# A change to a kernel

A Trainium2 kernel in raw Bass. Each change is traced through the code before it is run; then its result is given, and at the end why.

## The inputs

From the reference program:

~~~python
D_MODEL = 1024
BATCH = 1
SEQ = 256
DEPTH = 1
N_MEM = 256
SC_WIDTH = D_MODEL
SC_KERNEL = 3
CF_WIDTH = D_MODEL
CF_KERNEL = 31
XA_HEADS = 4
XA_HEAD_DIM = D_MODEL // XA_HEADS
PEER_HEADS = 8
PEER_NKEYS = 128
PEER_TOPK = 16
PEER_QDIM = 256
PEER_HALF = PEER_QDIM // 2
PEER_EXPERTS = PEER_NKEYS * PEER_NKEYS
PEER_CHUNK = 128
IN_COLS = 3 * SC_WIDTH + 2 * CF_WIDTH + 2 * D_MODEL
EPS = 1e-6
N_HEADS_A = 8
N_KV_A = 2
HEAD_DIM_A = 64
WINDOW = 128
BLOCK = 128
N_HEADS_B = 8
QK_NOPE = 64
QK_ROPE = 32
V_DIM_B = 64
Q_LORA = 256
KV_LORA = 128
ROPE_THETA = 10000.0
D_FF = 4 * D_MODEL
WIDTH_A = N_HEADS_A * HEAD_DIM_A
WIDTH_B = N_HEADS_B * V_DIM_B
KV_WIDTH_A = N_KV_A * HEAD_DIM_A
Q_HEAD_B = QK_NOPE + QK_ROPE
KV_HEAD_B = QK_NOPE + V_DIM_B
SPLITS = (D_MODEL, D_MODEL, WIDTH_A, KV_WIDTH_A, KV_WIDTH_A, Q_LORA, KV_LORA, QK_ROPE)
D_IN = int(sum(SPLITS))
SPLIT_IDX = tuple(int(i) for i in np.cumsum(SPLITS)[:-1])
_drawn_inputs = setup_inputs
def setup_inputs(seed=0):
    out = dict(first_inputs(seed))
    for name, value in second_inputs(seed + 1).items():
        if name != "x":
            out[name + "_2"] = value
    return out
def setup_inputs(seed=0):
    import zlib
    import numpy as np
    out = dict(_drawn_inputs(seed))
    spreads = {}
    factors = {'cf_b_pw1': 2.769,
     'cf_ln_g': 2.745,
     'cf_ln_b': 2.704,
     'norm_xa_g': 5.932,
     'norm_mem_g': 4.809,
     'q_a_norm_2': 7.439,
     'kv_a_norm_2': 4.657,
     'post_norm_mix_2': 3.743,
     'pre_norm_mlp_2': 12.825,
     'post_norm_mlp_2': 16.539,
     'sinks_2': 5.993}
    for name, (base, spread) in spreads.items():
        noise = np.random.default_rng([zlib.crc32(name.encode()), seed]).standard_normal(out[name].shape)
        drawn = base * np.exp(spread * noise) if base else spread * noise
        out[name] = __import__('jax').numpy.asarray(drawn.astype(out[name].dtype))
    for name, factor in factors.items():
        out[name] = (out[name] * factor).astype(out[name].dtype)
    return out
~~~

## The kernel

This version passes the check below. Parts that the changes do not touch are left out, as marked.

~~~python
from contextlib import ExitStack
import concourse.bass as bass
from concourse import mybir
F32, F32R, BF16 = mybir.dt.float32, mybir.dt.float32r, mybir.dt.bfloat16
I32, U32 = mybir.dt.int32, mybir.dt.uint32
ALU = mybir.AluOpType
ACT = mybir.ActivationFunctionType
AX = mybir.AxisListType.X
P = 128
SEQ = 256
D = 1024
DT = D // P
NC = SEQ // P
EPS = 1e-6
SCK, CFK = 3, 31
XH, XHD = 4, 256
PH, NKEYS, TOPK = 8, 128, 16
HA, HDA, KVA = 8, 64, 2
HB, NOPE, ROPE = 8, 64, 32
QHB, KVHB = NOPE + ROPE, 128
FF = 4096
RING, SLOT = 3, 2048
LEAD = 2
PAIRS = PH // 2
# ... lines 25 to 30 stand in the diff
C2 = 0.0019350051879882812
C3 = TWO_PI - C1 - C2
PI_IN = 3.1415925
HALF_PI = 1.5707963267948966
ROUND = 12582912.0
LOWEST = -3.0e38
# ... lines 37 to 41 left out
VEC_AT, NVEC = {}, 0
# ... lines 43 to 46 left out
CONST_AT, NCONST = {}, 0
# ... lines 48 to 50 left out
def plan():
    p = []
    def add(weight, blocks, name, per, engine, first=0):
        for n, b in enumerate(blocks):
            p.append((weight, b, [(name, first + n * per + j) for j in range(per)], engine))
    def other(name, n, engine, first=0):
        p.append((None, 0, [(name, first + i) for i in range(n)], engine))
# ... lines 58 to 70 left out
    add("w_mix_out", range(4), "mix", 2, "dve")
    add("w_q", range(4), "q", 2, "dve")
    other("xpv", XH, "dve")
    add("w_xo", range(4), "xo", 2, "dve")
    for pair in range(PAIRS):
        add("w_peer_q", [2 * pair, 2 * pair + 1], "pq", 2, "act", 4 * pair)
# ... lines 77 to 83 stand in the diff
    add("w_in_2", [8, 9], "qa", 2, "act")
    p.append(("w_kv_b_2", 0, [("kn", i) for i in range(HB)] + [("vb", i) for i in range(4)], "act"))
    other("krot", 1, "dve")
    p.append(("w_q_b_2", 0, [("qb", i) for i in range(HB)], "act"))
    for i in range(HA + HB + 3):
        if i >= 3:
            other(("apv", "bpv")[(i - 3) // HA], 1, "dve", (i - 3) % HA)
# ... lines 91 to 97 left out
    for half in range(2):
# ... lines 99 to 101 left out
PLAN = plan()
LOADS = [(weight, b) for weight, b, _, _ in PLAN if weight]
LOAD_AT = {key: i for i, key in enumerate(LOADS)}
# ... lines 105 to 107 left out
LOAD_OF = {tile: LOAD_AT[weight, b] for weight, b, tiles, _ in PLAN if weight for tile in tiles}
FREE_ORDER = []
_seen = {"act": 0, "dve": 0}
for _, _, _e in TILES:
    _seen[_e] += 1
    FREE_ORDER.append((_e, _seen[_e]))
BEFORE_GATHERS = LOAD_OF["pq", 15]
BEFORE_ATTENTION = LOAD_OF["ga", 0] + LEAD - 1
# ... lines 116 to 131 stand in the diff
NORMED = {}
_n = 0
for _name, _k in NORMS:
    if _name not in ("ln_mean", "xa", "mlp"):
        _n += _k
        NORMED[_name] = _n
SPLITS = {"h1": (8, 0, 0, None), "mem": (8, 1, 0, None), "sc": (8, 0, 0, ("gcf", 7)), "pw": (8, 1, 0, ("k", 7)),
          "merge": (8, 0, 0, ("sc", 7)), "xa": (8, 1, 0, ("pw", 7)), "o": (8, 0, 0, ("mix", 7)),
# ... lines 140 to 151 left out
def split_count(name, k):
    return SPLIT_ENDS[name] - SPLITS[name][0] + k + 1
UNITS = [("x", h) for h in range(XH)] + [("a", h) for h in range(HA)] + [("b", h) for h in range(HB)]
# ... lines 155 to 157 left out
def two_blocks(nc, T):
    ctx = ExitStack()
    with ctx:
        def sem(name):
            return ctx.enter_context(nc.semaphore(name))
        def sb(name, words, dt=F32):
            return ctx.enter_context(nc.sbuf_tensor(name, [P, words], dt))
        W = DT * SEQ
        CFW, CXW = CFK - 1 + SEQ, SCK - 1 + SEQ
# ... lines 167 to 169 left out
        x_res = sb("x_res", W)
        h_norm = sb("h_norm", W)
        squares = sb("squares", W)
        zeros = sb("zeros", P)
        mean_d = sb("mean_d", P)
        mean_q = sb("mean_q", P)
        mean_kv = sb("mean_kv", P)
        rstd = sb("rstd", SEQ)
# ... lines 178 to 183 stand in the diff
        sin_t = sb("sin_t", SEQ)
        cos_t = sb("cos_t", SEQ)
        turns = sb("turns", SEQ)
        probs = sb("probs", 2 * U2)
        probs_t = squares[:, 0:2 * U2]
        pos_i = probs[:, 0:SEQ].bitcast(I32)
        row_max = sb("row_max", 2 * NC)
        neg_max = sb("neg_max", 2 * NC)
        row_sum = sb("row_sum", 2 * NC)
        sink_e = sb("sink_e", 2 * NC)
# ... lines 194 to 204 left out
        (rows_early, scores, q_peer, cand, top_v, top_i, top_f, fin_v, fin_i, part_i, part_f, pick, expert, gates,
         gsum, stage, pre, gel, weight) = shared(
# ... lines 207 to 210 left out
            ("pre", 2 * TOPK, F32), ("gel", TOPK, F32), ("weight", 2 * TOPK, F32))
        x_hi = [sb("x_hi_a", W, F32R), x_hi_b]
        x_lo = [sb("x_lo_a", W, F32R), x_lo_b]
        (sig, cf_in, cx_in, c_buf, cf_acc, gate_sc, gate_cf) = shared(
            ("sig", W, F32),
            ("cf_in", DT * CFW, F32),
            ("cx_in", DT * CXW, F32),
            ("c_buf", W, F32),
# ... lines 219 to 228 stand in the diff
        late_places += [3 * RING, 3 * RING + 1]
        def expert_rows(k):
            if k < ROWS_EARLY:
                return rows_early[:, k * 2 * D:(k + 1) * 2 * D]
            at = late_places[k - ROWS_EARLY]
            return rows_late[:, at * 2 * D:(at + 1) * 2 * D]
        (gate_a, gate_b, q_a, k_a, v_a, c_q, c_kv, k_r, q_b, k_b, v_b, o_a) = shared(
            ("gate_a", W, F32), ("gate_b", W, F32), ("q_a", 4 * SEQ, F32), ("k_a", KVA * SEQ, F32),
            ("v_a", NC * P, F32), ("c_q", 2 * SEQ, F32), ("c_kv", SEQ, F32), ("k_r", SEQ, F32),
            ("q_b", HB * SEQ, F32), ("k_b", HB * SEQ, F32), ("v_b", NC * D, F32), ("o_a", 4 * SEQ, F32))
        alibi = squares[:, 2 * U2:]
        o_b = q_a
        (hid_hi, hid_lo, hid) = shared(("hid_hi", FH * SEQ, F32R), ("hid_lo", FH * SEQ, F32R), ("hid", 4 * SEQ, F32))
        x_hi.append(hid_hi)
        x_lo.append(hid_lo)
# ... lines 244 to 250 stand in the diff
            at = VEC_AT[name] + i
            return vec[:, at:at + n]
        def k_of(name, lo=0, hi=None):
            at = CONST_AT[name]
            n = dict(CONSTS)[name]
            return const[:, at + lo:at + (n if hi is None else hi)]
        ident = k_of("ident")
        def ct(buf, i, width=SEQ):
            return buf[:, i * width:(i + 1) * width]
        def acc(name, i, width=SEQ):
            return ACC[TILE_AT[name, i] % 4][:, 0:width]
        raw_landed = [sem(f"raw_landed{i}") for i in range(RING)]
        w_hi_ready = sem("w_hi_ready")
        w_lo_ready = {"dve": sem("w_lo_by_dve"), "pool": sem("w_lo_by_pool")}
        x_hi_ready = sem("x_hi_ready")
        x_lo_ready = sem("x_lo_ready")
# ... lines 267 to 274 left out
        filled = sem("filled")
        acc_ready = sem("acc_ready")
# ... lines 277 to 283 left out
        dve_step = sem("dve_step")
# ... lines 285 to 306 left out
        rows_landed = [sem(f"rows_landed{i}") for i in range(TOPK)]
        slot_seen = sem("slot_seen")
        dotted = sem("dotted")
        rows_free = sem("rows_free")
        gelu_done = sem("gelu_done")
# ... lines 312 to 318 stand in the diff
            key = id(s)
            counts[key] = counts.get(key, 0) + n
            return s, counts[key]
        def wait_drained(eng, name, i):
            engine, n = FREE_ORDER[TILE_AT[name, i]]
            eng.wait_ge(acc_freed[engine], n)
        def wait_tile(eng, name, i):
            eng.wait_ge(acc_ready, TILE_AT[name, i] + 1)
# ... lines 327 to 329 left out
        def w_lo_split(eng, api, i):
            eng.wait_ge(w_hi_ready, i + 1)
            if i >= RING:
                eng.wait_ge(acc_ready, LAST_TILE[i - RING] + 1)
            api.tensor_tensor(ring(w_lo, i), ring(raw, i), ring(w_hi, i).bitcast(F32),
                              ALU.subtract).then_inc(w_lo_ready[LO_BY[i][0]], 1)
        block = ctx.enter_context(nc.Block())
        @block.sync
        def _(sp):
            sp.dma_start(x_res[:].rearrange("p (t s) -> p t s", t=DT),
                         T["x_t"].rearrange("(t p) s -> p t s", p=P)).then_inc(x_landed, 16)
            def load(i):
                name, b = LOADS[i]
                if i >= RING:
                    engine, n = LO_BY[i - RING]
                    sp.wait_ge(w_lo_ready[engine], n)
                sp.dma_start(ring(raw, i), T[name][b]).then_inc(raw_landed[i % RING], 16)
            sp.dma_start(vec[:], T["vecs"]).then_inc(vec_landed, 16)
            load(0)
            load(1)
            sp.dma_start(const[:], T["consts"]).then_inc(const_landed, 16)
            sp.dma_start(mem_raw.rearrange("p (t s) -> p t s", t=DT),
                         T["mem_t"].rearrange("(t p) s -> p t s", p=P)).then_inc(mem_landed, 16)
            sp.dma_start(pos_i, T["positions_2"].to_broadcast([P, SEQ])).then_inc(pos_landed, 16)
            sp.dma_start(pos_ci[:], T["positions_col"]).then_inc(pos_landed, 16)
# ... lines 355 to 361 stand in the diff
            for half in range(2):
                tiles = slice(half * DT // 2, (half + 1) * DT // 2)
                sp.wait_ge(residual_added, DT + tiles.stop)
                sp.dma_start(T["out_t"].rearrange("(t p) s -> p t s", p=P)[:, tiles],
                             x_res[:].rearrange("p (t s) -> p t s", t=DT)[:, tiles]).then_inc(out_stored, 16)
            sp.wait_ge(out_stored, 32)
        @block.gpsimd
        def _(pool):
            g = nc.gpsimd
            g.memset(mean_d[:], 1.0 / D).then_inc(filled, 1)
            g.memset(mean_q[:], 1.0 / 256).then_inc(filled, 1)
            g.memset(mean_kv[:], 1.0 / 128).then_inc(filled, 1)
# ... lines 374 to 379 stand in the diff
                while n_lo[0] <= min(last, len(LOADS) - 1):
                    if LO_BY[n_lo[0]][0] == "pool":
                        w_lo_split(pool, g, n_lo[0])
                    n_lo[0] += 1
            subtract_to(BEFORE_GATHERS)
            def gathers(head, stage_at, first=False):
                if not first:
                    g.tensor_copy(stage_at, expert[:, bass.ds(head * TOPK, TOPK)]).then_inc(staged, 1)
                    pool.wait_ge(staged, head)
                for k in range(TOPK):
                    if first:
# ... lines 391 to 394 left out
                        elif k >= ROWS_EARLY + RING and (k - ROWS_EARLY - RING) % 2 == 0:
                            step = min((k - ROWS_EARLY - RING) // 2, RING - 1)
                            pool.wait_ge(acc_ready, LAST_TILE[BEFORE_GATHERS - RING + 1 + step] + 1)
                    else:
                        pool.wait_ge(rows_free, head * TOPK + (k + 1 - TOPK + DIAGS))
                        pool.sem_inc(slot_seen, 1)
                    g.indirect_dma_start(out=expert_rows(k), out_offset=None, in_=T["peer_uv"],
                                         in_offset=bass.IndirectOffsetOnAxis(ap=stage_at[:, k:k + 1], axis=0),
                                         ).then_inc(rows_landed[k], 16)
            pool.wait_ge(experts_known, 1)
            gathers(0, expert, first=True)
            gathers(1, stages[1])
            with pool.Fori(1, NC * PAIRS) as p:
# ... lines 408 to 414 stand in the diff
                _, h = UNITS[u]
                subtract_to(BEFORE_ATTENTION + (u - XH) // 2)
                if u >= XH + 2:
                    pool.wait_ge(s_front, u - 1)
                g.tensor_scalar(ct(alibi, u % 2, U2), dist[:], -float(2.0 ** (-(h + 1.0) * 8.0 / HA)), None,
                                ALU.mult).then_inc(alibi_scaled, 1)
# ... lines 421 to 424 left out
        def _(pe):
            tile = [0]
            def open_tile(name, i):
                t = tile[0]
                assert TILE_AT[name, i] == t, (name, i, t)
                if t >= 4:
                    engine, n = FREE_ORDER[t - 4]
                    pe.wait_ge(acc_freed[engine], n)
                tile[0] += 1
                return ACC[t % 4]
# ... lines 435 to 439 left out
            def halves(x, k, cols=slice(0, SEQ)):
                _, pair, first, _ = SPLITS[x]
                pe.wait_ge(x_lo_ready, split_count(x, k))
# ... lines 443 to 448 left out
            def linear(name, which, wname, b, x, kt, cols, lo=0, rows=P, first_k=0, after=None):
                w = slot(wname, b)
                for j, i in enumerate(which):
                    out = open_tile(name, i)
                    for k in range(kt):
                        at = k * cols + lo + j * P
                        mm = three(out[0:rows, 0:SEQ], [half[:, at:at + rows] for half in w],
# ... lines 456 to 462 left out
            def stat(name, ready, src=squares, ones=mean_d, only=None):
                n = NORM_AT[name]
                kt = NORMS[n][1]
                for k in range(kt) if only is None else only:
# ... lines 467 to 471 left out
                    mm = nc.tensor.matmul(STAT[:, 0:SEQ], ones[:], ct(src, k), start=(k == 0), stop=(k == kt - 1))
                    if k == kt - 1:
                        mm.then_inc(stat_ready, 1)
            def stat_sq(name, ones=mean_d, only=None):
                stat(name, lambda k: pe.wait_ge(squared, square_count(name, k)), squares, ones, only)
# ... lines 477 to 483 left out
            def attention(units, beside=lambda i: None):
                units = list(units)
                for i in range(len(units) + 3):
                    if i < len(units):
# ... lines 488 to 493 left out
                        for c in range(NC):
                            out, q = ct(SCORE[u % 2], c), slice(c * P, (c + 1) * P)
                            if kind == "x":
                                for k in range(2):
                                    mm = nc.tensor.matmul(out, ct(q_x, 2 * h + k)[:, q], ct(k_mem, 2 * h + k),
                                                          start=(k == 0), stop=(k == 1))
                            elif kind == "a":
                                r = slice(HDA * (h % 2), HDA * (h % 2) + HDA)
                                mm = nc.tensor.matmul(out, ct(q_a, h // 2)[r, q], ct(k_a, h // 4)[r, :],
                                                      start=True, stop=True)
                            else:
                                mm = nc.tensor.matmul(out, ct(q_b, h)[0:QHB, q], ct(k_b, h)[0:QHB, :],
                                                      start=True, stop=True)
                        mm.then_inc(s_ready, 1)
                    if 2 <= i < len(units) + 2:
# ... lines 509 to 512 left out
                        for m in range(2):
                            for c in range(NC):
                                mm = nc.tensor.transpose(ct(TRANS[u % 2], m * NC + c, P),
                                                         ct(probs, u % 2, U2)[:, c * SEQ + m * P:c * SEQ + (m + 1) * P], ident)
                        mm.then_inc(pt_ready, 1)
                    if i >= 3:
# ... lines 519 to 531 left out
                        for dst, values, row, at, width in parts:
                            for m in range(2):
                                mm = nc.tensor.matmul(dst, values[:, m * row + at:m * row + at + width], ct(pt, m),
# ... lines 535 to 550 left out
            for b in range(4):
                w = slot("w_kv", 4 + b)
                for c in range(NC):
                    out = open_tile("v", NC * b + c)
                    for k in range(DT):
                        mm = three(out[:, 0:256], halves("mem", k, slice(c * P, (c + 1) * P)),
# ... lines 557 to 571 left out
            for pair in range(PAIRS):
# ... lines 573 to 576 left out
                wait_drained(pe, "pq", 4 * pair + 3)
                for c in range(NC):
                    out = open_tile("score", NC * pair + c)
                    for j in range(4):
                        mm = nc.tensor.matmul(out[:, j * P:(j + 1) * P], ct(q_peer, (4 * pair + j) % 8)[:, c * P:(c + 1) * P],
                                              subkeys[:, (j % 2) * NKEYS:(j % 2 + 1) * NKEYS], start=True, stop=True)
                    mm.then_inc(acc_ready, 1)
                for n in range(4 if pair == 0 else 0):
                    c, half = divmod(n, 2)
                    out = open_tile("htok", n)
                    for j in range(4):
                        mm = nc.tensor.transpose(out[:, j * P:(j + 1) * P],
                                                 ct(h_norm, 4 * half + j)[:, c * P:(c + 1) * P], ident)
                    mm.then_inc(acc_ready, 1)
            def bracket(c, start):
                for half in range(2):
# ... lines 593 to 628 stand in the diff
                out = open_tile("va", c)
                for k in range(DT):
                    mm = three(out[:, 0:P], halves("h2", k, slice(c * P, (c + 1) * P)),
                               [half[:, k * 256 + P:(k + 1) * 256] for half in w], k == 0, k == DT - 1)
                mm.then_inc(acc_ready, 1)
            linear("ckv", range(1), "w_in_2_tail", 0, "h2", DT, P + ROPE)
            linear("kr", range(1), "w_in_2_tail", 0, "h2", DT, P + ROPE, lo=P, rows=ROPE)
            linear("cq", range(2), "w_in_2", 11, "h2", DT, 256)
# ... lines 637 to 641 left out
            for h in range(HB):
                out = open_tile("kn", h)
                three(out[0:NOPE, 0:SEQ], [half[:, h * KVHB:h * KVHB + NOPE] for half in w], halves("kv", 0),
                      True, True).then_inc(acc_ready, 1)
            for c in range(NC):
                for part in range(2):
                    out = open_tile("vb", 2 * c + part)
                    three(out[:, :], halves("kv", 0, slice(c * P, (c + 1) * P)),
                          [half[:, part * 512:(part + 1) * 512] for half in w], True, True).then_inc(acc_ready, 1)
# ... lines 651 to 653 left out
            nc.tensor.matmul(out[0:QHB, 0:SEQ], rot, k_r[NOPE:QHB, :], start=True, stop=True).then_inc(acc_ready, 1)
            w = slot("w_q_b_2", 0)
            for h in range(HB):
                out = open_tile("qb", h)
                for k in range(2):
                    at = k * HB * QHB + h * QHB
                    mm = three(out[0:QHB, 0:SEQ], [half[:, at:at + QHB] for half in w], halves("q", k), k == 0, k == 1)
# ... lines 661 to 688 left out
        def _(act):
            s = nc.scalar
            def square(name, ready, src):
                for k in range(dict(NORMS)[name]):
                    square_tile(name, k, ready, src)
# ... lines 694 to 698 left out
            def split_hi(x, k, ready, src, **scale):
                _, pair, first, reader = SPLITS[x]
# ... lines 701 to 704 left out
            def split_all(x, ready, src, at=0):
                for k in range(SPLITS[x][0]):
                    split_hi(x, k, ready, ct(src, at + k))
            n_hi = [0]
            def ahead(name, i):
                if (name, i) in LOAD_OF:
                    at = LOAD_OF[name, i]
                    round_to(min(at + LEAD, BEFORE_GATHERS) if at <= BEFORE_GATHERS else at + LEAD)
            def round_to(last):
                while n_hi[0] <= min(last, len(LOADS) - 1):
                    i = n_hi[0]
                    act.wait_ge(raw_landed[i % RING], 16 * (i // RING + 1))
                    if i >= RING:
                        act.wait_ge(acc_ready, LAST_TILE[i - RING] + 1)
                    s.activation(ring(w_hi, i), ring(raw, i), ACT.Copy).then_inc(w_hi_ready, 1)
                    n_hi[0] += 1
            def normed_tile(norm_name):
                first = NORMED[norm_name] - dict(NORMS)[norm_name]
                return lambda k: act.wait_ge(normed, first + k + 1)
            def drained_tile(name, of=lambda k: k):
                return lambda k: wait_drained(act, name, of(k))
            def root(name):
                act.wait_ge(stat_ready, NORM_AT[name] + 1)
                n = ROOTS.index(name)
                if n:
                    if ROOTS[n - 1] in SCALED:
                        wait_drained(act, {"xa": "q", "mlp": "up"}[ROOTS[n - 1]], 0)
                    else:
                        act.wait_ge(normed, NORMED[ROOTS[n - 1]])
                s.activation(root_buf[:], STAT[:, 0:SEQ], ACT.Sqrt, bias=eps[:, 0:1]).then_inc(rooted, 1)
            def drain(name, i, out, func=ACT.Copy, width=SEQ, bias=None, rows=slice(0, P)):
# ... lines 736 to 738 left out
                s.activation(out, acc(name, i, width)[rows, :], func, **more).then_inc(acc_freed["act"], 1)
            def softmax(units, beside=lambda i: None):
                units = list(units)
                for i in range(len(units) + 1):
                    if i < len(units):
# ... lines 744 to 748 left out
                        for c in range(NC):
                            at = NC * (u % 2) + c
# ... lines 751 to 755 left out
                            s.activation(p_c, src, ACT.Exp, bias=neg_max[:, at:at + 1], scale=scale,
                                         accum_out=row_sum[:, at:at + 1]).then_inc(s_exp, 1)
                            if kind == "a":
                                s.activation(sink_e[:, at:at + 1], v("sinks_2", h), ACT.Exp,
                                             bias=neg_max[:, at:at + 1]).then_inc(s_sink, 1)
                    beside(i)
                    if i >= 1:
                        u = units[i - 1]
                        act.wait_ge(pt_ready, u + 1)
                        if u >= 2 and u - 2 >= units[0]:
                            kind2, h2 = UNITS[u - 2]
                            wait_tile(act, PV_TILES[kind2], h2)
# ... lines 768 to 774 stand in the diff
            round_to(1)
            for b in range(4):
                for i in range(2 * b, 2 * b + 2):
                    drain("g", i, ct(sig, i), ACT.Sigmoid, bias=v("cf_b_pw1", 8 + i))
                ahead("a", 2 * b)
                if b == 0:
                    act.wait_ge(mem_landed, 16)
                    square("mem", lambda k: None, mem_raw)
# ... lines 783 to 785 left out
                    split_all("mem", normed_tile("mem"), mem_raw)
# ... lines 787 to 798 left out
            for b in range(4):
                for c in range(NC):
                    i = NC * b + c
                    drain("v", i, v_mem[:, c * D + b * 256:c * D + (b + 1) * 256], width=256)
                    split_hi("sc", i, drained_tile("b"), ct(c_buf, i))
# ... lines 804 to 811 left out
                normed_tile("ln_var")(i)
# ... lines 813 to 822 left out
            for i in range(8):
                ahead("mix", i)
                square_tile("xa", i, drained_tile("mix"), x_res)
# ... lines 826 to 830 left out
            split_all("o", drained_tile("xpv", lambda k: k // 2), o_x)
            for i in range(8):
                ahead("xo", i)
                square_tile("peer", i, drained_tile("xo"), x_res)
            root("peer")
            split_all("peer", normed_tile("peer"), h_norm)
            def exp_gates(p):
                act.wait_ge(gates_in, p + 1)
                at = gates[:, bass.ds(p * K2, K2)]
                s.activation(at, at, ACT.Exp).then_inc(gates_exp, 1)
            for pair in range(PAIRS):
                for i in range(4 * pair, 4 * pair + 4):
                    drain("pq", i, ct(q_peer, i % 8))
                for c in range(NC):
                    drain("score", NC * pair + c, ct(scores, c * PAIRS + pair, 512), width=512)
                for i in range(4 if pair == 0 else 0):
# ... lines 847 to 875 stand in the diff
                for half in range(2):
                    ins = s.activation(ct(k_a, kv)[half * HDA:(half + 1) * HDA, :],
                                       acc("ka", 0)[kv * HDA:(kv + 1) * HDA, :], ACT.Copy)
                    if kv == KVA - 1 and half == 1:
                        ins.then_inc(acc_freed["act"], 1)
# ... lines 881 to 884 left out
            s.activation(k_r[NOPE:QHB, :], acc("kr", 0)[0:ROPE, :], ACT.Copy).then_inc(acc_freed["act"], 1)
            square("kv_a", drained_tile("ckv"), c_kv)
# ... lines 887 to 889 left out
            square("q_a", drained_tile("cq"), c_q)
            split_all("kv", normed_tile("kv_a"), c_kv)
            for i in range(2):
                drain("qa", i, ct(q_a, i))
            root("q_a")
            split_all("q", normed_tile("q_a"), c_q)
            for i in range(2, 4):
                drain("qa", i, ct(q_a, i))
            for h in range(HB):
                ahead("kn", h)
                wait_tile(act, "kn", h)
                s.activation(ct(k_b, h)[0:NOPE, :], acc("kn", h)[0:NOPE, :], ACT.Copy).then_inc(acc_freed["act"], 1)
# ... lines 902 to 921 left out
            for name, gate in (("ga", gate_a), ("gb", gate_b)):
                wait_drained(act, name, DT - 1)
                for half in range(2):
                    at = ct(gate, half, 4 * SEQ)
# ... lines 926 to 934 left out
                square_tile("post_mix", i, drained_tile("wo"), h_norm)
# ... lines 936 to 939 left out
                square_tile("mlp", i, lambda k: None, x_res)
# ... lines 941 to 950 left out
                        square_tile("post_mlp", i, drained_tile("down", lambda k: 8 + k), h_norm)
            root("post_mlp")
        @block.vector
        def _(dve):
            w_ = nc.vector
            def link(ins, s=None):
                dve.wait_ge(*done(ins, dve_step if s is None else s))
# ... lines 958 to 960 left out
            def norm(name, src, gain, dst, by=None):
                rstd_of(name, by)
                for i in range(NORMS[NORM_AT[name]][1]):
                    tok = done(w_.scalar_tensor_tensor(out=ct(dst, i), in0=ct(src, i), scalar=v(gain, i),
                                                       in1=rstd[:] if by is None else by,
                                                       op0=ALU.mult, op1=ALU.mult), normed)
                dve.wait_ge(*tok)
            def split_lo(x, k, src, gain=None):
                _, pair, first, reader = SPLITS[x]
# ... lines 970 to 973 left out
                if gain is None:
                    ins = w_.tensor_tensor(out, src, hi, ALU.subtract)
                else:
                    ins = w_.scalar_tensor_tensor(out=out, in0=src, scalar=v(gain, k), in1=hi,
                                                  op0=ALU.mult, op1=ALU.subtract)
                ins.then_inc(x_lo_ready, 1)
            def split_all(x, src):
                for k in range(SPLITS[x][0]):
                    split_lo(x, k, ct(src, k))
            def norm_split(name, src, gain, dst, x):
                rstd_of(name)
                k = NORMS[NORM_AT[name]][1]
                for i in range(k + 1):
                    if i < k:
                        done(w_.scalar_tensor_tensor(out=ct(dst, i), in0=ct(src, i), scalar=v(gain, i),
                                                     in1=rstd[:], op0=ALU.mult, op1=ALU.mult), normed)
                    if i:
                        split_lo(x, i - 1, ct(dst, i - 1))
# ... lines 992 to 996 left out
            def subtract_to(last):
                while n_lo[0] <= min(last, len(LOADS) - 1):
                    if LO_BY[n_lo[0]][0] == "dve":
                        w_lo_split(dve, w_, n_lo[0])
                    n_lo[0] += 1
            def freed(ins):
                return done(ins, acc_freed["dve"])
# ... lines 1004 to 1045 left out
            def conformer_taps():
                for pair in range(4):
                    last = {}
                    for k in range(CFK):
                        for i in (2 * pair, 2 * pair + 1):
# ... lines 1051 to 1055 left out
                            else:
                                dve.wait_ge(*last[i])
                                ins = w_.scalar_tensor_tensor(out=ct(cf_acc, i) if k == CFK - 1 else sums, in0=src,
# ... lines 1059 to 1205 left out
            def top16(rows, step):
# ... lines 1207 to 1211 left out
                last = [None] * len(rows)
# ... lines 1213 to 1231 left out
            def choose(p):
# ... lines 1233 to 1261 left out
                w_.tensor_copy(expert[:, bass.ds(p * K2, K2)], part_f[:]).then_inc(experts_known, 1)
                fv = fin_v[:].rearrange("p (h k) -> p h k", h=2)
                gp = gates[:, bass.ds(p * K2, K2)].rearrange("p (h k) -> p h k", h=2)
                w_.tensor_tensor(gp, fv, fv[:, :, 0:1].to_broadcast([P, 2, TOPK]), ALU.subtract).then_inc(gates_in, 1)
# ... lines 1266 to 1280 left out
            for i in range(0, 8, 2):
                ahead("pq", i)
            wait_drained(dve, "score", 0)
            for _ in choose(0):
                pass
# ... lines 1286 to 1338 stand in the diff
            norm_split("kv_a", c_kv, "kv_a_norm_2", c_kv, "kv")
            ahead("qa", 0)
            norm_split("q_a", c_q, "q_a_norm_2", c_q, "q")
            ahead("qa", 2)
            ahead("kn", 0)
            def rotate(name, i, raw_rows):
                wait_tile(dve, name, i)
                link(w_.tensor_tensor(turns[r, :], acc(name, i)[r, :], sin_t[r, :], ALU.mult))
                link(w_.tensor_tensor(raw_rows, raw_rows, cos_t[r, :], ALU.mult))
                dve.wait_ge(*freed(w_.tensor_tensor(raw_rows, raw_rows, turns[r, :], ALU.add)))
# ... lines 1349 to 1381 left out
            def post_norm(name, gain, scaled_for=None):
                rstd_of(name)
                for i in range(DT + 1):
                    if i < DT:
                        tok = done(w_.scalar_tensor_tensor(out=ct(h_norm, i), in0=ct(h_norm, i), scalar=v(gain, i),
# ... lines 1387 to 1393 left out
                    last = tok
# ... lines 1395 to 1437 left out
    half = ROPE // 2
# ... lines 1439 to 1476 left out
    arrays["w_in_2"] = host_tiles(one["w_in_2"][:, :whole], 256)
# ... lines 1478 to 1485 left out
~~~

## The check

Each version is built for the chip and then run in the instruction-level simulator with its race detector on. The run must end, and the outputs must be finite and agree with the reference within bounds. A version can fail by a data race, a semaphore race, a deadlock, NaN or inf, wrong values, a read of memory that it has not written, or a refusal by the build. The simulator fills memory that was never written with NaN and refuses most reads of bytes that still belong to an earlier tile.

## Change 1, to the kernel above

~~~diff
--- before.py
+++ after.py
@@ -25,6 +25,7 @@
 ROWS_EARLY, ROWS_LATE = 5, 11
 GROUP = 4
 DIAGS = 8
+LAST_GROUPS = ((0, 4), (4, 8), (8, 12), (12, 14), (14, 15), (15, 16))
 FH = FF // P // 2
 TWO_PI = 6.283185307179586
 C1 = 6.28125
@@ -77,7 +78,6 @@
         other("score", NC, "act", NC * pair)
         if pair == 0:
             other("htok", 4, "act")
-    other("yt", 4, "dve")
     p.append(("w_in_2", 10, [("ka", 0), ("va", 0), ("va", 1)], "act"))
     p.append(("w_in_2_tail", 0, [("ckv", 0), ("kr", 0)], "act"))
     add("w_in_2", [11], "cq", 2, "act")
@@ -116,16 +116,16 @@
 DVE_BUSY = ([("w_in", b) for b in (*range(12), *range(20, 28))]
             + [("w_kv", b) for b in range(4, 8)] + [("cf_w_pw2", b) for b in range(2)]
             + [("w_peer_q", b) for b in range(2, 6)]
-            + [("w_in_2", b) for b in range(2, 8)])
-LATE_QUERIES = range(LOAD_OF["pq", 12], BEFORE_GATHERS + 1)
+            + [("w_in_2", b) for b in (2, 3, 4, 5, 6, 7, 11)])
+BY_DVE = range(LOAD_OF["pq", 12], BEFORE_GATHERS + 3)
 LO_BY = []
 _seen = {"dve": 0, "pool": 0}
 for _i in range(len(LOADS)):
-    _e = "pool" if _i % 3 == 2 and _i not in LATE_QUERIES or LOADS[_i] in DVE_BUSY else "dve"
+    _e = "pool" if _i % 3 == 2 and _i not in BY_DVE or LOADS[_i] in DVE_BUSY else "dve"
     _seen[_e] += 1
     LO_BY.append((_e, _seen[_e]))
-NORMS = [("mix", 8), ("mem", 8), ("ln_mean", 8), ("ln_var", 8), ("xa", 8), ("peer", 8), ("final", 8),
-         ("mix2", 8), ("kv_a", 1), ("q_a", 2), ("post_mix", 8), ("mlp", 8), ("post_mlp", 8)]
+NORMS = [("mix", 8), ("mem", 8), ("ln_mean", 8), ("ln_var", 8), ("xa", 8), ("peer", 8),
+         ("kv_a", 1), ("q_a", 2), ("post_mix", 8), ("mlp", 8), ("post_mlp", 8)]
 SQUARES = [(name, k) for name, k in NORMS if name != "ln_mean"]
 ROOTS = [name for name, _ in NORMS if name != "ln_mean"]
 NORM_AT = {name: i for i, (name, _) in enumerate(NORMS)}
@@ -178,6 +178,9 @@
         root_buf = sb("root_buf", SEQ)
         eps = sb("eps", 1)
         pos_row = sb("pos_row", SEQ)
+        eps_squared = sb("eps_squared", 1)
+        gain_h = sb("gain_h", DT)
+        gain_square = sb("gain_square", DT)
         pos_ci = sb("pos_ci", NC, I32)
         pos_col = sb("pos_col", NC)
         dist = sb("dist", NC * SEQ)
@@ -219,10 +222,20 @@
             ("cf_acc", W, F32), ("gate_sc", W, F32), ("gate_cf", W, F32))
         k_mem, v_mem, q_x, o_x, mem_raw = cf_in[:, 0:W], cx_in[:, 0:NC * D], c_buf, sig, cf_acc
         h_tok = squares
-        y_tok, diag = h_norm[:, 0:D], h_norm[:, D:D + DIAGS * P]
+        square_gains, diag = h_norm[:, 0:D], h_norm[:, D:D + DIAGS * P]
         onehot = probs[:].bitcast(BF16)[:, 0:2 * TOPK * TOPK]
         top_work = [turns, root_buf]
         stages = [stage[:, i * TOPK:(i + 1) * TOPK] for i in range(2)]
+        def x_half(c, half):
+            return x_res[:].rearrange("p (t s) -> p t s", t=DT)[:, 4 * half:4 * half + 4, c * P:(c + 1) * P]
+        def x_piece(c, k):
+            return x_res[:, k * SEQ + c * P:k * SEQ + (c + 1) * P]
+        def h_piece(c, k):
+            return squares[:, c * D + k * P:c * D + (k + 1) * P]
+        def h_tile(k):
+            return squares[:].rearrange("p (c t s) -> p t c s", c=NC, t=DT)[:, k]
+        def by_chunk(tile):
+            return tile.rearrange("p (c s) -> p c s", c=NC)
         late_places = list(range(RING))
         for load in range(BEFORE_GATHERS - RING + 1, BEFORE_GATHERS + 1):
             late_places += [RING + load % RING, 2 * RING + load % RING]
@@ -244,7 +257,8 @@
         psum = [ctx.enter_context(nc.psum_tensor(f"bank{i}", [P, 512], F32)) for i in range(8)]
         ACC = psum[0:4]
         STAT, SCORE, TRANS = psum[4], psum[5:7], (psum[7], psum[4])
-        Y_ACC = [psum[5:7], (psum[7], psum[4])]
+        Y_ACC = [psum[5:7], (psum[4], psum[7])]
+        H_STAT, X_STAT = psum[5], psum[6]
         TAP_ACC = psum[5:7]
         SHORT_ACC, RSTD_PS = psum[7][:, 0:SEQ], psum[7][:, SEQ:2 * SEQ]
         def v(name, i=0, n=1):
@@ -312,7 +326,13 @@
         weight_ready = sem("weight_ready")
         diag_ready = sem("diag_ready")
         y_ready = sem("y_ready")
-        y_copied = sem("y_copied")
+        y_added = sem("y_added")
+        x_squared = sem("x_squared")
+        gains_spread = sem("gains_spread")
+        x_stat = sem("x_stat")
+        x_rooted = sem("x_rooted")
+        h_ready = sem("h_ready")
+        residual_scaled = sem("residual_scaled")
         counts = {}
         def done(ins, s, n=1):
             ins.then_inc(s, n)
@@ -355,7 +375,6 @@
             sp.dma_start(subkeys[:].rearrange("p (a n) -> p a n", a=2), T["subkeys_t"].rearrange("a c n -> c a n")).then_inc(subkeys_landed, 16)
             for i in range(2, BEFORE_GATHERS + 1):
                 load(i)
-            sp.wait_ge(dotted, NC * PH * TOPK)
             sp.wait_ge(rows_free, NC * PH * TOPK - TOPK + DIAGS + ROWS_EARLY + RING)
             for i in range(BEFORE_GATHERS + 1, len(LOADS)):
                 load(i)
@@ -374,6 +393,7 @@
             g.memset(zeros[:], 0.0).then_inc(filled, 1)
             g.memset(cf_in[:].rearrange("p (t s) -> p t s", t=DT)[:, :, 0:CFK - 1], 0.0).then_inc(filled, 1)
             g.memset(cx_in[:].rearrange("p (t s) -> p t s", t=DT)[:, :, 0:SCK - 1], 0.0).then_inc(filled, 1)
+            g.memset(eps_squared[:], EPS * EPS).then_inc(filled, 1)
             g.memset(eps[:], EPS).then_inc(filled, 1)
             n_lo = [0]
             def subtract_to(last):
@@ -408,7 +428,7 @@
                 pool.wait_ge(experts_known, p + 1)
                 gathers(p * 2, stages[0])
                 gathers(p * 2 + 1, stages[1])
-            pool.wait_ge(y_ready, NC)
+            pool.wait_ge(x_lo_ready, split_count("h2", DT - 1))
             subtract_to(BEFORE_ATTENTION)
             wait_tile(pool, "ka", 0)
             for u in range(XH, XH + HA):
@@ -593,36 +613,40 @@
                     mm = nc.tensor.matmul(Y_ACC[c][half][:, :], zeros[:], const[:, 0:512],
                                           start=start, stop=not start)
                 return mm
-            def add_rows(c, j):
+            def add_rows(c, j, last=False):
                 for k in range(TOPK):
                     pe.wait_ge(diag_ready, j * TOPK + (k + 1))
-                    for half in range(2):
-                        mm = nc.tensor.matmul(Y_ACC[c][half][:, :], ct(diag, k % DIAGS, P),
-                                              expert_rows(k)[:, D + half * 512:D + (half + 1) * 512],
-                                              start=False, stop=False)
-                    mm.then_inc(rows_free, 1)
-            def y_to_channels(c):
-                pe.wait_ge(y_copied, 2 * c + 2)
-                for half in range(2):
-                    out = open_tile("yt", 2 * c + half)
-                    for j in range(4):
-                        at = (4 * half + j) * P
-                        mm = nc.tensor.transpose(out[:, j * P:(j + 1) * P], y_tok[:, at:at + P], ident)
-                    mm.then_inc(acc_ready, 1)
+                    for t in range(DT):
+                        mm = nc.tensor.matmul(ct(Y_ACC[c][t // 4], t % 4, P),
+                                              expert_rows(k)[:, D + t * P:D + (t + 1) * P], ct(diag, k % DIAGS, P),
+                                              start=False, stop=last and k == TOPK - 1 and t % 4 == 3)
+                        if last and k == TOPK - 1 and t == DT // 2 - 1:
+                            mm.then_inc(y_ready, 1)
+                    mm.then_inc(y_ready if last and k == TOPK - 1 else rows_free, 1)
+            def x_stats(c):
+                pe.wait_ge(gains_spread, DT)
+                for k in range(DT):
+                    pe.wait_ge(x_squared, 2 * c + 1 + k // 4)
+                    mm = nc.tensor.matmul(H_STAT[:, 0:P], ct(square_gains, k, P), h_piece(c, k),
+                                          start=(k == 0), stop=(k == DT - 1))
+                mm.then_inc(x_stat, 1)
+                for k in range(DT):
+                    mm = nc.tensor.matmul(X_STAT[:, 0:P], mean_d[:], h_piece(c, k), start=(k == 0), stop=(k == DT - 1))
+                mm.then_inc(x_stat, 1)
             pe.sem_inc(rows_free, DIAGS)
             bracket(0, True)
             with pe.Fori(0, PH) as j:
                 add_rows(0, j)
-            bracket(0, False).then_inc(y_ready, 1)
+            bracket(0, False).then_inc(y_ready, 2)
             bracket(1, True)
             add_rows(1, PH)
-            y_to_channels(0)
-            with pe.Fori(PH + 1, 2 * PH) as j:
+            add_rows(1, PH + 1)
+            x_stats(0)
+            with pe.Fori(PH + 2, 2 * PH - 1) as j:
                 add_rows(1, j)
-            bracket(1, False).then_inc(y_ready, 1)
-            y_to_channels(1)
-            stat_sq("final")
-            stat_sq("mix2")
+            add_rows(1, 2 * PH - 1, last=True)
+            pe.wait_ge(x_rooted, 2)
+            x_stats(1)
             linear("ka", range(1), "w_in_2", 10, "h2", DT, 256)
             w = slot("w_in_2", 10)
             for c in range(NC):
@@ -768,7 +792,7 @@
                         s.activation(ct(probs_t, u % 2, U2), TRANS[u % 2][:, :], ACT.Copy).then_inc(pt_copied, 1)
             act.wait_ge(x_landed, 16)
             square("mix", lambda k: None, x_res)
-            act.wait_ge(filled, 7)
+            act.wait_ge(filled, 8)
             round_to(0)
             root("mix")
             split_all("h1", normed_tile("mix"), h_norm)
@@ -847,29 +871,54 @@
                     drain("htok", i, h_tok[:, i * 512:(i + 1) * 512], width=512)
                 if pair == PAIRS - 2:
                     exp_gates(0)
-            def head(g_, side):
-                for q in range(TOPK // GROUP):
-                    at = side * TOPK + q * GROUP
-                    act.wait_ge(dotted, g_ * TOPK + (q + 1) * GROUP)
-                    s.activation(gel[:, q * GROUP:(q + 1) * GROUP], pre[:, at:at + GROUP], ACT.Gelu).then_inc(gelu_done, 1)
+            def head(g_, side, groups=None):
+                for q, (lo, hi) in enumerate(groups or [(at, at + GROUP) for at in range(0, TOPK, GROUP)]):
+                    act.wait_ge(dotted, g_ * TOPK + hi)
+                    s.activation(gel[:, lo:hi], pre[:, side * TOPK + lo:side * TOPK + hi], ACT.Gelu).then_inc(gelu_done, 1)
                     act.wait_ge(weight_ready, g_ * (TOPK // GROUP) + (q + 1))
-                    for k in range(q * GROUP, (q + 1) * GROUP):
+                    for k in range(lo, hi):
                         act.wait_ge(rows_free, g_ * TOPK + (k + 1))
                         s.activation(ct(diag, k % DIAGS, P), ident, ACT.Copy,
                                      scale=weight[:, side * TOPK + k:side * TOPK + k + 1]).then_inc(diag_ready, 1)
-            with act.Fori(0, NC * PAIRS - 1) as p:
+                    if groups and q in (2, 3):
+                        act.wait_ge(rows_free, g_ * TOPK + DIAGS + ROWS_EARLY + RING + 2 * (q - 2) + 1)
+                        round_to(BEFORE_GATHERS + q - 1)
+            def square_x(c):
+                for half in range(2):
+                    act.wait_ge(y_added, 2 * c + half + 1)
+                    s.activation(squares[:, c * D + half * 512:c * D + (half + 1) * 512].rearrange("p (t s) -> p t s", t=4),
+                                 x_half(c, half), ACT.Square).then_inc(x_squared, 1)
+            def root_of_h(c):
+                act.wait_ge(x_stat, 2 * c + 1)
+                if c:
+                    act.wait_ge(residual_scaled, DT)
+                s.activation(pos_row[:, 0:P], H_STAT[:, 0:P], ACT.Sqrt, bias=eps_squared[:, 0:1]).then_inc(x_rooted, 1)
+            def root_of_x(c):
+                act.wait_ge(x_stat, 2 * c + 2)
+                s.activation(pos_row[:, P:2 * P], X_STAT[:, 0:P], ACT.Sqrt, bias=eps[:, 0:1]).then_inc(x_rooted, 1)
+            with act.Fori(0, PAIRS) as p:
+                head(p * 2, 0)
+                exp_gates(p + 1)
+                head(p * 2 + 1, 1)
+            head(PH, 0)
+            exp_gates(PAIRS + 1)
+            square_x(0)
+            head(PH + 1, 1)
+            root_of_h(0)
+            root_of_x(0)
+            with act.Fori(PAIRS + 1, NC * PAIRS - 1) as p:
                 head(p * 2, 0)
                 exp_gates(p + 1)
                 head(p * 2 + 1, 1)
             head(NC * PH - 2, 0)
-            head(NC * PH - 1, 1)
-            square("final", drained_tile("yt", lambda k: 2 + k // 4), x_res)
-            root("final")
-            act.wait_ge(y_ready, NC)
-            round_to(BEFORE_GATHERS + 2)
-            square("mix2", normed_tile("final"), x_res)
-            root("mix2")
-            split_all("h2", normed_tile("mix2"), h_norm)
+            head(NC * PH - 1, 1, LAST_GROUPS)
+            s.activation(sink_e[:, 0:1], eps[:, 0:1], ACT.Sqrt)
+            square_x(1)
+            root_of_h(1)
+            for k in range(DT):
+                act.wait_ge(h_ready, DT + k + 1)
+                s.activation(by_chunk(ct(x_hi[0], k)), h_tile(k), ACT.Copy).then_inc(x_hi_ready, 1)
+            root_of_x(1)
             ahead("ka", 0)
             wait_tile(act, "ka", 0)
             for kv in range(KVA):
@@ -1286,53 +1335,94 @@
             for i in range(8, 16, 2):
                 ahead("pq", i)
             wait_drained(dve, "htok", 3)
-            def products(g_, c, side, pieces=()):
+            def products(g_, c, side, pieces=(), last=False):
                 pieces = iter(pieces)
-                def weigh(q):
-                    at = side * TOPK + q * GROUP
+                def weigh(q, lo, hi):
                     dve.wait_ge(gelu_done, g_ * (TOPK // GROUP) + (q + 1))
-                    w_.tensor_tensor(weight[:, at:at + GROUP], gel[:, q * GROUP:(q + 1) * GROUP],
-                                     gates[:, bass.ds(g_ * TOPK + q * GROUP, GROUP)], ALU.mult).then_inc(weight_ready, 1)
+                    w_.tensor_tensor(weight[:, side * TOPK + lo:side * TOPK + hi], gel[:, lo:hi],
+                                     gates[:, bass.ds(g_ * TOPK + lo, hi - lo)], ALU.mult).then_inc(weight_ready, 1)
                 for k in range(TOPK):
                     dve.wait_ge(rows_landed[k], g_ * 16 + 16)
                     row = expert_rows(k)[:, 0:D]
                     w_.scalar_tensor_tensor(out=row, in0=row, scalar=1.0, in1=h_tok[:, c * D:(c + 1) * D],
                                             op0=ALU.mult, op1=ALU.mult,
                                             accum_out=pre[:, side * TOPK + k:side * TOPK + k + 1]).then_inc(dotted, 1)
+                    if last:
+                        for q, (lo, hi) in enumerate(LAST_GROUPS):
+                            if k == hi - 1:
+                                weigh(q, lo, hi)
+                                if q == 3:
+                                    dve.wait_ge(rows_free, g_ * TOPK + DIAGS + ROWS_EARLY + RING + 2)
+                                    subtract_to(BEFORE_GATHERS + 1)
+                        continue
                     if k >= 3 and k % 2:
                         next(pieces, None)
                     if k >= GROUP and k % GROUP == 1:
-                        weigh(k // GROUP - 1)
+                        weigh(k // GROUP - 1, k // GROUP * GROUP - GROUP, k // GROUP * GROUP)
                 for _ in pieces:
                     pass
-                weigh(TOPK // GROUP - 1)
+                if not last:
+                    weigh(TOPK // GROUP - 1, TOPK - GROUP, TOPK)
             def take_y(c):
-                dve.wait_ge(y_ready, c + 1)
                 for half in range(2):
-                    w_.tensor_copy(y_tok[:, half * 512:(half + 1) * 512], Y_ACC[c][half][:, :]).then_inc(y_copied, 1)
-                for half in range(2):
-                    wait_tile(dve, "yt", 2 * c + half)
-                    xs = x_res[:].rearrange("p (t s) -> p t s", t=DT)[:, 4 * half:4 * half + 4, c * P:(c + 1) * P]
-                    tok = freed(w_.tensor_tensor(xs, acc("yt", 2 * c + half, 512).rearrange("p (t s) -> p t s", t=4),
-                                                 xs, ALU.add))
+                    dve.wait_ge(y_ready, 2 * c + half + 1)
+                    tok = done(w_.tensor_tensor(x_half(c, half), Y_ACC[c][half][:, :].rearrange("p (t s) -> p t s", t=4),
+                                                x_half(c, half), ALU.add), y_added)
                 dve.wait_ge(*tok)
+            def spread_gains():
+                final, mix = v("final_norm_g", 0, DT), v("pre_norm_mix_2", 0, DT)
+                link(w_.tensor_tensor(gain_h[:], final, mix, ALU.mult))
+                link(w_.tensor_tensor(gain_square[:], final, final, ALU.mult))
+                link(w_.tensor_scalar(gain_square[:], gain_square[:], EPS, 1.0 / D, ALU.add, ALU.mult))
+                for k in range(DT):
+                    w_.tensor_scalar(ct(square_gains, k, P), zeros[:], gain_square[:, k:k + 1], None,
+                                     ALU.add).then_inc(gains_spread, 1)
+            def h_of(c, k):
+                w_.scalar_tensor_tensor(out=h_piece(c, k), in0=x_piece(c, k), scalar=gain_h[:, k:k + 1],
+                                        in1=rstd[:, 0:P], op0=ALU.mult, op1=ALU.mult).then_inc(h_ready, 1)
+            def scale_residual(c):
+                for k in range(DT):
+                    tok = done(w_.scalar_tensor_tensor(out=x_piece(c, k), in0=x_piece(c, k), scalar=v("final_norm_g", k),
+                                                       in1=rstd[:, P:2 * P], op0=ALU.mult, op1=ALU.mult), residual_scaled)
+                return tok
+            def norm_first_chunk():
+                dve.wait_ge(x_rooted, 2)
+                link(w_.reciprocal(rstd[:], pos_row[:]))
+                for k in range(DT):
+                    h_of(0, k)
+                dve.wait_ge(h_ready, DT)
+                scale_residual(0)
             def pair(p, c):
                 products(p * 2, c, 0, choose_next(p))
                 products(p * 2 + 1, c, 1)
             pair(0, 0)
             with dve.Fori(1, PAIRS) as p:
                 pair(p, 0)
+            spread_gains()
             products(PH, 1, 0, choose_next(PAIRS))
             take_y(0)
             products(PH + 1, 1, 1)
-            with dve.Fori(PAIRS + 1, NC * PAIRS - 1) as p:
+            pair(PAIRS + 1, 1)
+            norm_first_chunk()
+            with dve.Fori(PAIRS + 2, NC * PAIRS - 1) as p:
                 pair(p, 1)
             products(NC * PH - 2, 1, 0, finish(NC * PAIRS - 1))
-            products(NC * PH - 1, 1, 1)
+            products(NC * PH - 1, 1, 1, last=True)
             take_y(1)
-            norm("final", x_res, "final_norm_g", x_res)
-            subtract_to(BEFORE_GATHERS + 1)
-            norm_split("mix2", x_res, "pre_norm_mix_2", h_norm, "h2")
+            subtract_to(BEFORE_GATHERS + 2)
+            dve.wait_ge(x_rooted, 3)
+            link(w_.reciprocal(rstd[:, 0:P], pos_row[:, 0:P]))
+            dve.wait_ge(x_stat, 4)
+            h_of(1, 0)
+            for k in range(DT):
+                if k + 1 < DT:
+                    h_of(1, k + 1)
+                dve.wait_ge(x_hi_ready, split_count("h2", k))
+                w_.tensor_tensor(by_chunk(ct(x_lo[0], k)), h_tile(k), by_chunk(ct(x_hi[0], k).bitcast(F32)),
+                                 ALU.subtract).then_inc(x_lo_ready, 1)
+            dve.wait_ge(x_rooted, 4)
+            link(w_.reciprocal(rstd[:, P:2 * P], pos_row[:, P:2 * P]))
+            dve.wait_ge(*scale_residual(1))
             ahead("ka", 0)
             ahead("ckv", 0)
             ahead("cq", 0)
~~~

### Trace

1. Hunks in order.
 - LAST_GROUPS is added.
 - The "yt" tiles leave PLAN. Load ("w_in_2", 11) goes to Pool, and BY_DVE extends to BEFORE_GATHERS+2 (BG below). "final" and "mix2" leave NORMS.
 - New buffers are eps_squared, gain_h and gain_square. `square_gains` takes h_norm[:, 0:D]. There are view helpers on x_res and squares.
 - Y_ACC[1] becomes banks 4, 7. H_STAT and X_STAT are banks 5, 6.
 - Seven semaphores replace y_copied.
 - SP loses its `dotted` wait. Pool gets one more memset and waits x_lo_ready instead of y_ready.
 - PE accumulates y transposed and computes x_stats. ACT gets square_x, the roots and the x_hi copies. DVE gets take_y, gains, h_of, scale_residual and the x_lo subtractions.

2. Tiles. Four "yt" tiles go, so later tile numbers fall by 4 and keep their bank modulo 4. FREE_ORDER is rebuilt from TILES. Every printed "yt" user is removed.

3. Transposed accumulation. `matmul(ct(Y_ACC[c][t // 4], t % 4, P), expert_rows(k)[:, D + t*P:...], ct(diag, ...))` gives rows.T @ diag, which is [channel, token] scaled by the token weight. t=5 lands in bank index 1, columns 128..255. `take_y` views the bank as (t s), t=4, and adds it to `x_half`, with tiles 4*half.. and tokens c*P... The layouts agree. The opening bracket starts all 512 columns of both banks, and all later matmuls have start=False, so each adds.

4. Does dropping bracket(1, False) lose a needed close? Only columns 384..511 see stop=True. The Trainium skill's PSUM page says last_mm behaves as flag 0 and that hardware allows a synchronised read in mid-group; here the read also follows the stop=True on the last matmul into its bank. The read waits for y_ready 3, raised by t=3 of the last row. Matmuls complete in order, so t=0..2 have landed. PE is then writing bank 7 while DVE reads bank 4.

5. y_ready values. bracket(0, False) adds 2, meeting the waits for 1 and 2; the last row makes 3 and 4. The increment of 2 sits on the final bracket matmul, which follows all writes. The skill lists compute increments as 1, so a larger one is a small build risk; `done(ins, s, n=1)` already takes a count.

6. rows_free. The initial 8 plus 255 rows gives 263, as the last row signals y_ready. SP waits 256-16+8+5+3 = 256. ACT diag waits reach 15*16+16 = 256, and Pool's reach 248. All are reachable.

7. Early weight work in head 15.
 - Places: k=5..7 are raw slots, k=8 and k=9 are w_hi and w_lo of (BG-2)%3, and k=10 and k=11 those of (BG-1)%3.
 - Load BG+1 shares BG-2's slot. ACT at q=2 waits 240+16+1 = 257, which is 248+9, so row k=8 is read. At q=3 it waits 259, so k=10 is read. DVE waits 258, so k=9 is read.
 - Could these waits hang? At q=2 diags 0..11 are issued, so k=8 can finish. At q=3 diags 0..13 are issued, covering k=10. DVE reaches its wait after weigh(3). ACT's round_to(BG+1) precedes gelu 3, so w_hi_ready is met.
 - SP's loads need rows_free 256, which is k=7. That chain passes through diag, weight, gelu and dotted≥8, so the removed dotted wait is implied for slots 5..7.

8. Group counts. gelu_done and weight_ready go to 60+1..60+6. Each side waits the same number in turn, and dotted waits are 240+hi, each after k=hi-1. No circular wait forms.

9. Loop splits. PE runs heads 0..7, 8, 9, x_stats(0), 10..14, 15. ACT runs 0..7, 8, 9, roots, 10..13, 14, 15. DVE runs 0..7, 8, take_y(0), 9, 10, 11, norm_first_chunk, 12, 13, 14, 15. exp_gates(5) waits gates_in 6, made by choose_next(4) inside head 8.
 - PE's x_stats(0) waits gains_spread 8, issued before head 8 on DVE, and x_squared 2, from ACT after y_added 2. ACT head 9 needs PE head 9, which comes first.

10. squares as storage. square_x(0) writes squares[0:1024], the h_tok of chunk 0, after y_added, hence after all chunk 0 dots. DVE still reads 1024..2047 for heads 9 to 15. square_x(1) writes that half only after y_added 3. Is h_of(0) overwriting data PE still reads? x_rooted 2 follows x_stat 2, the end of both sums. For chunk 1, `dve.wait_ge(x_stat, 4)` does the same.

11. Banks 5 and 6. Chunk 0's y was read before x_squared 1. x_stats(1) waits x_rooted 2, so ACT has read both banks. Later scores need q_a drained by ACT, after root_of_x(1). Bank 4 is reused as STAT only after x_stats(1), whose waits include y_added 4.

12. pos_row and rstd. root_of_h(1) waits residual_scaled 8, after DVE consumed both roots of chunk 0. DVE's reciprocals are linked. The earlier readers of pos_row, and any rstd use in choose, are not printed. pos_i shares probs, which the x attention overwrites, so that source is consumed long before.

13. Arithmetic. With M = mean(g²x²) and r² = mean(x²)+eps, the second norm is x·g·g2 / sqrt(M + eps·r²) = x·g·g2 / sqrt(mean((g²+eps)x²) + eps²). gain_square is (g²+EPS)/D and the bias is EPS². X_STAT uses mean_d with eps. Both match, and the residual x·g/r is made by scale_residual.

14. h2 halves. ACT copies h_tile(k), [P, 2, 128], into by_chunk(x_hi[0]) after h_ready 8+k+1. DVE subtracts after x_hi_ready, which also orders its own h_of write. Is a split_hi wait missing? Pair 0's earlier readers as `x_hi` and `x_lo` are matmuls whose tiles were drained before the expert loops; its placement among the shared buffers is not printed.

15. scale_residual. For chunk 0 it follows `dve.wait_ge(h_ready, DT)`. For chunk 1, every x_lo subtraction has waited on ACT seeing the matching h. The last token is waited before later residual work.

16. Pool and the alibi. alibi is squares[1024:2048]; Pool now waits x_lo_ready for h2's last tile, the last reader there. Load BG+3 is Pool's, and PE needs it only for "cq". ACT squares of ckv overwrite squares[0:256] only after matmuls that waited for x_lo.

17. filled. Three means, zeros, cf, cx, eps_squared and eps make 8, and ACT waits 8. eps is read only by ACT in the printed lines, and the memsets before it keep counts up to 6. The dummy Sqrt into sink_e comes before everything that writes sink_e again, with ACT's wait for x_stat 3, which follows square_x(1), in between.

18. Operands. zeros is 128 wide and the pointer scalars are [P, 1] fp32. Y_ACC is the only PSUM input of its DVE add. 17 new words per partition are little.

19. Weighing. No printed line gives a fault. The riskiest access is the rounding of load BG+1 into the slot of row k=8 during head 15, closed by the rows_free wait at 257. Residual doubt lies in the omitted pos_row readers, h2's placement and the increment by 2. The forecast is a pass.

Verdict before the run: it passes the check (chance of passing: 77 in 100).

### Result

The version passed the check. It also gave the right result on a Trainium2 chip.

## Why change 1 passed

A near version failed with a data race:

~~~text
RaceCondition: Single-core race (core 0)
WRITE(squares) without proper synchronization with prior op READ(squares) which is PE instruction #5295, but this WRITE is only synchronized with PE instructions through #5294.
Prior Instruction I-6286 :  PE Matmult out=[dt.float32@bank6_set:[[512, 128], [1, 128]]] in=[dt.float32@squares_set+1024:[[2048, 128], [1, 128]], dt.float32@mean_d_set:[[128, 128], [1, 128]]] start_tensor_calc=True stop_tensor_calc=False tile_size=(128, 128) tile_position=(0, 0) 
[cut]
~~~

From that version to this one:

~~~diff
--- before.py
+++ after.py
@@ -1413,4 +1413,5 @@
             dve.wait_ge(x_rooted, 3)
             link(w_.reciprocal(rstd[:, 0:P], pos_row[:, 0:P]))
+            dve.wait_ge(x_stat, 4)
             h_of(1, 0)
             for k in range(DT):
~~~

The fragile place is chunk 1 of `squares`. `x_stats(1)` reads `h_piece(1, k)` twice: first against `square_gains` into `H_STAT`, which takes `x_stat` to 3, then against `mean_d` into `X_STAT`, which takes it to 4. `root_of_h(1)` needs only 3, so `dve.wait_ge(x_rooted, 3)` proves only the first sum. `h_of(1, 0)` then overwrites `h_piece(1, 0)`, at offset 1024, which the second sum may not have read. The line `dve.wait_ge(x_stat, 4)` covers both sums.

The near version lacks that line. Its message names a PE read of `squares_set+1024` with `mean_d_set`, output in bank 6, `start_tensor_calc=True`: the k=0 matmul of the second sum. The write is ordered only through PE #5294, likely the last matmul of the first sum, while the read is #5295. The message does not name the writing instruction; it is likely `h_of(1, 0)`.

Chunk 0 needs no such line. `norm_first_chunk` waits for `x_rooted` 2, which `root_of_x(0)` raises only after `x_stat` 2.

The deciding rule comes from the message and the code: an in-place overwrite must be ordered after every reader. The Trainium skill's architecture page also says that engines synchronise only through semaphores.

The trace in hindsight. The forecast was right. Step 10 decided it: it asked whether `h_of` overwrites data PE still reads, and closed chunk 0 with `x_rooted` 2 and chunk 1 with `dve.wait_ge(x_stat, 4)`, the exact line the near version lacks. Step 19 nevertheless named another access, row k=8 under the wait for 257, as the riskiest; that count holds. One sentence of step 11 is false: `x_squared` 1 follows only `y_added` 1, the read of bank 5. The read of bank 6 is covered by `x_squared` 2, which `x_stats(0)` waits for before its first write to bank 6, so the step's conclusion stands.

Steps 12 and 14 rested on left-out lines: the other readers of `pos_row` and the placement of h2. The passing run shows no race there. It also shows that the build accepts `bracket(0, False).then_inc(y_ready, 2)`, and the chip run gave the right result with it.

To carry over. When a buffer that feeds two reductions is then overwritten in place, check that the writer waits for the later reduction, since a wait on a result of the first proves nothing about the second's reads.
